# A change to a kernel

A Trainium2 kernel in raw Bass. Each change is traced through the code before it is run; then its result is given, and at the end why.

## The inputs

From the reference program:

~~~python
D_MODEL = 1024
BATCH = 1
SEQ = 512
DEPTH = 1
CHUNK = 64
Q_BLOCK = 128
ROPE_THETA = 10000.0
EPS = 1e-6
GN_EPS = 1e-5
NEG_BIG = -1e30
A_HEADS = 8
A_HEAD_DIM = 64
IDX_HEADS = 8
IDX_DIM = 64
TOPK_MAX = 256
A_WIDTH = A_HEADS * A_HEAD_DIM
R_HEADS = 4
R_QK_DIM = 128
R_V_DIM = 256
R_WIDTH = R_HEADS * R_V_DIM
D_FF = 2816
PLE_DIM = 256
IN_SPLITS = (
    A_HEADS * A_HEAD_DIM,
    A_HEAD_DIM,
    A_HEAD_DIM,
    IDX_HEADS * IDX_DIM,
    IDX_DIM,
    IDX_HEADS,
    R_HEADS * R_QK_DIM,
    R_HEADS * R_QK_DIM,
    R_HEADS * R_V_DIM,
    R_HEADS * R_V_DIM,
    D_MODEL,
    D_MODEL,
)
IN_WIDTH = sum(IN_SPLITS)
N_MIXERS = 4
NORM_EPS = 1e-6
GLA_HEADS = 4
GLA_DK = D_MODEL // 2
GLA_DV = D_MODEL
GLA_RANK = 16
GLA_TAU = 16.0
GLA_CHUNK = 64
GLA_IN = 2 * GLA_DK + 2 * GLA_DV + GLA_RANK
RWKV_HEAD = 64
RWKV_HEADS = D_MODEL // RWKV_HEAD
RWKV_DECAY_RANK = 64
RWKV_A_RANK = 64
RWKV_GATE_RANK = 128
RWKV_GN_EPS = 64e-5
RWKV_SHIFT_MIXES = 6
SB_HEADS = 16
def setup_inputs(seed=0):
    out = dict(first_inputs(seed))
    for name, value in second_inputs(seed + 1).items():
        if name != "x":
            out[name + "_2"] = value
    return out
def setup_inputs(seed=0):
    import zlib
    import numpy as np
    out = dict(_drawn_inputs(seed))
    spreads = {}
    factors = {'ffn1_norm': 3.48,
     'ret_gn': 4.979,
     'ffn2_norm': 3.613,
     'ple_norm': 31.231,
     'l0_gla_out_norm_2': 5.097,
     'l0_norm2_2': 4.155,
     'l0_ffn_conv_b_2': 4.284,
     'final_norm_2': 8.376}
    for name, (base, spread) in spreads.items():
        noise = np.random.default_rng([zlib.crc32(name.encode()), seed]).standard_normal(out[name].shape)
        drawn = base * np.exp(spread * noise) if base else spread * noise
        out[name] = jnp.asarray(drawn.astype(out[name].dtype))
    for name, factor in factors.items():
        out[name] = (out[name] * factor).astype(out[name].dtype)
    return out
~~~

## The kernel

This version passes the check below. Parts that the changes do not touch are left out, as marked.

~~~python
from contextlib import ExitStack
import numpy as np
import concourse.bass as bass
from concourse import mybir
F32 = mybir.dt.float32
F32R = mybir.dt.float32r
I32 = mybir.dt.int32
ALU = mybir.AluOpType
ACT = mybir.ActivationFunctionType
AX_X = mybir.AxisListType.X
P = 128
S = 512
# ... lines 13 to 20 left out
A_HEADS, A_DIM = 8, 64
# ... lines 22 to 24 left out
G_HEADS, G_DK, G_DV, G_RANK, G_TAU = 4, 128, 256, 16, 16.0
# ... lines 26 to 29 left out
TAKEN = -3.0e38
# ... lines 31 to 63 left out
       ("rv", 1),
       ("rq", 2), ("rscore", 1), ("topk", 3, 5),
       ("rk", 2), ("index", 2, 2), ("ry", 1), ("rsq", 1), ("topk", 3, 6),
       ("rg", 2, 0), ("rsum", 1), ("rot", "rq", 2), ("topk", 3, 7),
       ("rg", 2, 1), ("rfin", 1), ("rot", "rk", 2),
       ("rv", 2), ("index", 2, 3), ("topk", 2, 0), ("rlo", 1),
       ("rq", 3), ("rscore", 2), ("index", 1, 0), ("topk", 2, 1),
       ("rk", 3), ("ry", 2), ("rsq", 2), ("index", 1, 1), ("topk", 2, 2), ("topk", 2, 3),
       ("rg", 3, 0), ("index", 1, 2),
       ("rg", 3, 1), ("rsum", 2), ("rot", "rq", 3), ("topk", 2, 4), ("index", 1, 3), ("rfin", 2),
       ("rot", "rk", 3), ("topk", 2, 5),
       ("aq", 0),
       ("rv", 3), ("rot", "aq", 0), ("topk", 2, 6), ("rlo", 2),
       ("aq", 1), ("rscore", 3), ("topk", 2, 7),
       ("aq", 2), ("ry", 3), ("rsq", 3), ("rot", "aq", 1), ("topk", 1, 0),
       ("aq", 3), ("rsum", 3), ("rot", "aq", 2), ("rfin", 3),
       ("gb", 0), ("gate", "gb", 0), ("rot", "aq", 3), ("rlo", 3), ("gate", "ga", 0), ("topk", 1, 1),
       ("ga", 0), ("logits", 3), ("topk", 1, 2), ("topk", 1, 3), ("topk", 1, 4),
       ("wb", 0), ("logits", 0), ("topk", 1, 5), ("probs", 3),
       ("gb", 1), ("attend", 3), ("gate", "gb", 1),
       ("wb", 1), ("logits", 2), ("topk", 1, 6), ("topk", 1, 7), ("probs", 0),
       ("gb", 2), ("attend", 0), ("gate", "gb", 2), ("probs", 2),
       ("wb", 2), ("attend", 2), ("logits", 1), ("probs", 1),
       ("gb", 3), ("attend", 1), ("gate", "gb", 3),
       ("wb", 3),
       ("wa", 0), ("mg", 0), ("ga", 1), ("gate", "ga", 1), ("mg", 1), ("ga", 2), ("gate", "ga", 2), ("wa", 2), ("mg", 2),
       ("ga", 3), ("gate", "ga", 3), ("mg", 3)]
for _m in range(4, KD):
# ... lines 92 to 98 stand in the diff
       ("gsc", 3), ("gt", 1), ("gr", 2), ("gkv", 3), ("gr", 3), ("gout", 3), ("gn", 2), ("gt", 2), ("gt", 3),
       ("gr", 4), ("res", 3), ("gr", 5), ("gn", 3), ("gt", 4), ("gt", 5), ("gr", 6), ("gt", 6), ("gr", 7),
       ("gt", 7)]
GLA += [("gwout", m) for m in range(KD)]
PROJECTS = {"avw": (1, 1), "rv": (2, 2), "rg": (1, 1), "kk": (1, 1), "iq": (1, 1), "rq": (1, 1), "rk": (1, 1),
            "aq": (1, 1), "attend": (0, 1), "wa": (1, 2), "ga": (1, 1), "gb": (1, 1), "wb": (1, 1), "wout": (1, 1),
            "pgate": (1, 1), "pproj": (1, 4), "gva": (3, 4), "alpha": (0, 4), "gk": (1, 1), "gq": (1, 1),
            "gv": (2, 2), "gr": (1, 1), "gout": (0, 2), "gwout": (1, 1)}
GATES = ("rg", "ga", "gb", "pgate", "gr")
ROPE = ("kk", "iq", "aq", "rq", "rk")
class Plan:
    def __init__(self):
        self.slabs = self.tiles = self.mids = 0
        self.release = []
        self.width = []
        self.first = {}
    def up(self, name):
        self.first[name] = (self.slabs, self.tiles)
        for _ in range(2 * KF):
            self.tiles += 1
            self.release.append(("tile", self.tiles))
            self.width.append(SLAB)
        self.slabs += 2 * KF
    def down(self, name):
        self.first[name] = (self.slabs, self.tiles)
        for _ in range(KD):
            self.tiles += 1
            for s in range(DOWN_SLABS - 1):
# ... lines 127 to 132 left out
    def steps(self, name, steps):
        self.first[name] = (self.slabs, self.tiles)
        for step in steps:
# ... lines 136 to 138 left out
            for i in range(slabs):
                self.release.append(("tile", self.tiles))
                self.width.append({"avw": KD * AVW, "gva": min(3, KD - 3 * i) * GVA}.get(step[0], SLAB))
            self.slabs += slabs
def layer_program(nc, A, out):
# ... lines 144 to 150 left out
    plan.steps("gla", GLA)
# ... lines 152 to 154 left out
    with ExitStack() as ctx:
# ... lines 156 to 165 left out
        tmp = sb("tmp", [P, 6, S])
# ... lines 167 to 169 left out
        ones = sb("ones", [P, P])
        cols = sb("cols", [P, NCOLS])
        consts = sb("consts", [P, NCONST])
        eps = sb("eps", [P, 2])
        rstd_tok = sb("rstd_tok", [P, NT])
        small = sb("small", [P, 176])
        gate_t, up_t, sq = tmp[:, 0:2, :], tmp[:, 2:4, :], tmp[:, 4:6, :]
# ... lines 177 to 180 left out
        neg_max, row_sum, row_max, row_inv = (small[:, c:c + 16] for c in (16, 32, 64, 80))
        v_mean = small[:, 56:64]
        top8 = small[:, 168:176]
        head_sq, head_root, head_x, head_rstd = (small[:, c:c + 16] for c in (96, 112, 128, 144))
        ident = consts[:, C_ID:C_ID + P]
        gain_sq, tok_root = small[:, 40:48], small[:, 24:32]
# ... lines 187 to 189 left out
        with ExitStack() as region:
            yr_hi = sb("yr_hi", [P, KD, S], F32R, region)
            yr_lo = sb("yr_lo", [P, KD, S], F32R, region)
            with ExitStack() as inner:
# ... lines 194 to 196 left out
                bias = sb("bias", [P, NT * (NT + 1) // 2 * P], F32, inner)
# ... lines 198 to 215 left out
        with ExitStack() as region:
            gy_hi = sb("gy_hi", [P, KD, S], F32R, region)
            gy_lo = sb("gy_lo", [P, KD, S], F32R, region)
            gcum = sb("gcum", [P, G_HEADS, S], F32, region)
# ... lines 220 to 224 left out
            with ExitStack() as inner:
# ... lines 226 to 230 left out
                gsc = sb("gsc", [P, NT, P], F32, inner)
                gst = sb("gst", [P, 7, G_DV], F32, inner)
                go = sb("go", [P, G_HEADS, NT, G_DV], F32, inner)
# ... lines 234 to 314 left out
        al_ln = sem("al_ln")
        al_ready = sem("al_ready")
        gd_ready = sem("gd_ready")
# ... lines 318 to 332 left out
        gate_steps = [s[1:] if s[0] == "gate" else s for s in MIX + PLE_STEPS + GLA if s[0] in ("rg", "gate", "pgate", "gr")]
# ... lines 334 to 336 left out
                split_steps += [(s, 0), (s, 1)]
            elif s[0] in ("attend", "mg"):
                split_steps += [(s, 0)]
        split_steps += [(("gt", c), 0) for c in range(KD)]
        made_steps = [s for s in split_steps if s[0][0] != "attend"]
        lo_steps = [s for s in split_steps if s[0][0] != "rlo"]
        index_units = {b: A_HEADS * i for i, b in enumerate((3, 2, 1))}
        logit_steps = [s for s in MIX if s[0] == "logits"]
        attend_steps = [s for s in MIX if s[0] == "attend"]
        pt_base = {}
        for s in attend_steps:
            pt_base[s] = sum(2 * (t[1] + 1) for t in attend_steps[:attend_steps.index(s)])
        FFNS = 3
        def nth(steps, step):
            return steps.index(step)
        def gates_before(step):
            before = {"rg": 1, "ga": 1, "gb": 1, "pgate": 2, "gr": 2}[step[0]]
            return before * KF + nth(gate_steps, step)
        tmp_flat = tmp.rearrange("p a b -> p (a b)")
        z_gate, z_up = tmp_flat[:, 0:S + 2], tmp_flat[:, S + 2:2 * S + 4]
        y_gate = [tmp_flat[:, 2 * S + 4:3 * S + 4], tmp_flat[:, 3 * S + 4:4 * S + 4]]
        y_up, conv_v = tmp_flat[:, 4 * S + 4:5 * S + 4], side[:, 0, :]
        TABLES = [(C_INV_A, 0.25, cos_a, None), (C_INV_A, 0.0, sin_a, C_SGN_A),
                  (C_INV_R, 0.25, up_t[:, 0, :], None), (C_INV_R, 0.0, up_t[:, 1, :], C_SGN_R)]
        GATES_FFN = [0, KF + nth(gate_steps, ("pgate", 0)), 2 * KF + len(gate_steps)]
        bias_at = {0: 0, 1: P, 2: 3 * P, 3: 6 * P}
        wts_at = {0: 0, 1: 4 * P, 2: 7 * P, 3: 9 * P}
        probs_at = {3: 0, 0: 8 * S, 2: 0, 1: 6 * S}
        def probs_of(b, hd):
            n = (b + 1) * P
            return probs[:, probs_at[b] + hd * n:probs_at[b] + (hd + 1) * n]
        def state_bank(c):
            at = (c // 2) % 2 * G_DV
            return aux[:, c // 4 * 2 + c % 2, at:at + G_DV]
        def blk(b):
            return slice(b * P, (b + 1) * P)
        def load_count(n):
            return 16 * (n // RING + 1)
        block = ctx.enter_context(nc.Block())
        @block.sync
        def _(sp):
            def load(n, src):
                if n >= RING:
                    sp.wait_ge(lo_ready, n - RING + 1)
                sp.dma_start(w_raw[:, n % RING, 0:plan.width[n]], src).then_inc(raw_loaded[n % RING], 16)
            def load_up(name, w, first=0):
                n0 = plan.first[name][0]
                with sp.Fori(first // RING, 2 * KF // RING) as i:
                    for j in range(RING):
                        sp.wait_ge(lo_ready, i * RING + (n0 + j - RING + 1))
                        sp.dma_start(w_raw[:, (n0 + j) % RING, :], w[i * RING + j]).then_inc(raw_loaded[(n0 + j) % RING], 16)
            def load_down(name, w):
                n0 = plan.first[name][0]
                with sp.Fori(0, 2) as i:
                    for j in range(4 * DOWN_SLABS):
                        width, at = plan.width[n0 + j], (j % DOWN_SLABS) * SLAB
                        sp.wait_ge(lo_ready, i * (4 * DOWN_SLABS) + (n0 + j - RING + 1))
                        sp.dma_start(w_raw[:, (n0 + j) % RING, 0:width],
                                     w[i * 4 + j // DOWN_SLABS][:, at:at + width]).then_inc(raw_loaded[(n0 + j) % RING], 16)
            load(0, A["w_up1"][0])
            sp.dma_start(cols[:, :], A["vectors"]).then_inc(vec_loaded, 16)
            for c in range(KD):
# ... lines 399 to 459 left out
        def _(pool):
            pool.memset(ones[:, :], 1.0).then_inc(consts_set, 1)
            pool.memset(eps[:, 0:1], NORM_EPS).then_inc(consts_set, 1)
            pool.memset(eps[:, 1:2], GN_EPS).then_inc(consts_set, 1)
            def lo_part(slot, width, count):
                pool.wait_ge(hi_ready, count)
                for at in range(0, width, SLAB // 2):
                    part = slice(at, min(at + SLAB // 2, width))
                    ins = pool.tensor_tensor(w_lo[:, slot, part], w_raw[:, slot, part], w_hi[:, slot, part].bitcast(F32), ALU.subtract)
# ... lines 469 to 481 left out
            def rotate(of):
# ... lines 483 to 496 left out
                pool.tensor_tensor(dst, dst, y, ALU.add).then_inc(rope_ready, 1)
# ... lines 498 to 502 left out
            for step in MIX:
# ... lines 504 to 507 left out
                if step[0] == "rv":
                    for i in range(2):
                        pool.wait_ge(mean_ready, 2 * step[1] + i + 1)
                        part, mean = rv[:, step[1] % 2, 2 * i:2 * i + 2, :], v_mean[:, 4 * (step[1] % 2) + 2 * i:4 * (step[1] % 2) + 2 * i + 2]
                        pool.tensor_tensor(part, part, mean.unsqueeze(2).to_broadcast([P, 2, R_V]), ALU.add).then_inc(rv_ready, 1)
                if step[0] == "rlo":
                    for half in range(2):
                        pool.wait_ge(split_hi, nth(split_steps, (step, half)) + 1)
                        c = 2 * step[1] + half
                        pool.tensor_tensor(yr_lo[:, c, :], y_sq[:, half, :], yr_hi[:, c, :].bitcast(F32), ALU.subtract).then_inc(yr_ready, 1)
# ... lines 518 to 531 left out
        def _(act):
# ... lines 533 to 547 left out
            def norm_chunk(k, c, gain, tile=None):
                if tile is not None:
                    act.wait_ge(tile_freed, tile + 1)
                if gain is not None:
                    act.activation(u_hi[:, c, :], h[:, c, :], ACT.Copy, scale=gain).then_inc(u_hi_ready, 1)
# ... lines 553 to 556 left out
            def root_tok(stat):
                act.wait_ge(stat_done, stat)
                act.activation(tok_root[:, 0:NT], aux[:, 0, 0:NT], ACT.Sqrt, bias=eps[:, 0:1], scale=1.0 / D).then_inc(root_ready, 1)
            def root(k):
                act.wait_ge(stat_done, k + 1)
                act.activation(sq[:, 1, :], aux[:, 0, :], ACT.Sqrt, bias=eps[:, 0:1], scale=1.0 / D).then_inc(root_ready, 1)
# ... lines 563 to 582 left out
            def conv_up(f, name):
# ... lines 584 to 586 left out
                def last_tap(part, dst, i2, p):
                    act.wait_ge(tile_freed, i2 * 2 + (t0 + 2 * p + part + 1))
                    act.activation(dst, (z_gate, z_up)[part][:, 2:2 + S], ACT.Identity, scale=conv_col("conv_w2", i2, p, part),
                                   bias=conv_col("conv_b", i2, p, part)).then_inc(conv_tap, 1)
# ... lines 591 to 615 left out
            def ffn_down(name, k, gain):
                n0, t0 = plan.first[name]
                for m in range(KD):
                    if m < KD - 1:
                        split_slabs(n0 + DOWN_SLABS * (m + 1) + RING)
                    if name == "down3" and m == KD - 1:
                        act.wait_ge(sq_ready, SQ[6] + len(POOL_OUT))
                        for c in POOL_OUT:
                            act.activation(h[:, c, :], h[:, c, :], ACT.Copy, scale=col("final_norm_2", c)).then_inc(gained, 1)
                        act.activation(small[:, 4:5], eps[:, 0:1], ACT.Sqrt)
# ... lines 626 to 636 left out
            def table(i):
                dst, scale = TABLES[i][2:]
                act.wait_ge(angle_ready, i + 1)
                act.activation(dst, gate_t[:, 1, :], ACT.Sin, scale=1.0 if scale is None else consts[:, scale:scale + 1]).then_inc(table_ready, 1)
# ... lines 641 to 647 left out
            for c in range(KD):
                act.wait_ge(x_loaded[c], 16)
                act.activation(u_hi[:, c, :], h[:, c, :], ACT.Copy, scale=col("ffn1_norm", c)).then_inc(u_hi_ready, 1)
# ... lines 651 to 662 left out
            for step in MIX:
# ... lines 664 to 675 left out
                elif kind == "index":
                    nk = (step[1] + 1) * P
                    for hd in range(2 * step[2], 2 * step[2] + 2):
# ... lines 679 to 682 left out
                        act.activation(sq[:, j % 2, 0:nk], aux[:, 2 + j % 2, 0:nk], ACT.Relu, scale=A_DIM ** -0.5).then_inc(idx_relu, 1)
# ... lines 684 to 689 left out
                elif kind == "rsum":
                    act.wait_ge(var_ready, step[1] + 1)
                    act.activation(y_sq[:, 1, :], y_sq[:, 0, :], ACT.Sqrt).then_inc(root_ready, 1)
# ... lines 693 to 695 left out
                elif kind == "logits":
                    b, i = step[1], nth(logit_steps, step)
                    act.wait_ge(neg_ready, i + 1)
                    for hd in range(A_HEADS):
                        act.activation(probs_of(b, hd), probs_of(b, hd), ACT.Exp, bias=neg_max[:, 8 * (i % 2) + hd:8 * (i % 2) + hd + 1],
                                       accum_out=row_sum[:, 8 * (i % 2) + hd:8 * (i % 2) + hd + 1]).then_inc(exp_done, 1)
                elif kind == "attend":
# ... lines 703 to 708 left out
                    act.activation(ya_hi[:, :, blk(b)], tmp[:, 0, :].rearrange("p (c q) -> p c q", c=4), ACT.Copy).then_inc(split_hi, 1)
# ... lines 710 to 721 left out
                act.activation(sq[:, m % 2, :], h[:, m, :], ACT.Square).then_inc(sq_ready, 1)
            def gla_hi(c):
                if c < KD - 1:
                    act.wait_ge(u_used, c + 1)
                act.wait_ge(h_updated, c + 1)
                act.activation(u_hi[:, c, :], h[:, c, :], ACT.Copy, scale=small[:, 48 + c:49 + c]).then_inc(u_hi_ready, 1)
            for step in PLE_STEPS:
                n, t = plan.first[step]
                if step[0] == "pgate":
                    m = step[1]
                    if m == KD - 1:
                        for c in range(KD - 1):
                            gla_hi(c)
                    else:
                        split_slabs(n + PROJECTS["pgate"][0] + RING)
                    act.wait_ge(tile_freed, t + 1)
                    if m >= 2:
                        act.wait_ge(h_updated, m - 1)
                    act.activation(aux[:, 2 + m % 2, :], gate_t[:, m % 2, :], ACT.Sigmoid).then_inc(gate_act, 1)
                    if 2 <= m < KD - 1:
                        if m > 2:
                            gla_square(m - 1)
                    elif m == KD - 1:
                        gla_square(KD - 2)
                elif step[1] == 1:
                    gla_square(0)
                    gla_square(1)
                split_slabs(n + PROJECTS[step[0]][0] + RING)
            gla_hi(KD - 1)
            act.dma_start(walpha[0:G_RANK, :], A["w_alpha"]).then_inc(ple_loaded, 16)
            gla_square(KD - 1)
            act.wait_ge(ms2_ready, 1)
            act.activation(tok_root, tok_ms, ACT.Sqrt).then_inc(root_ready, 2)
            for step in GLA:
                kind = step[0]
                n, t = plan.first[step]
                if kind in GATES:
                    split_slabs(n + PROJECTS[kind][0] + RING)
                if kind == "alpha":
                    for c in range(G_HEADS):
                        act.wait_ge(tile_freed, t + c + 1)
                        act.activation(tmp[:, c, :], gcum[:, c, :], ACT.Abs).then_inc(al_ln, 1)
                    for c in range(G_HEADS):
                        act.wait_ge(al_ln, c + 1)
                        act.activation(tmp[:, c, :], tmp[:, c, :], ACT.Exp, scale=-1.0).then_inc(al_ln, 1)
                    for c in range(G_HEADS):
                        act.wait_ge(al_ln, G_HEADS + c + 1)
# ... lines 769 to 775 stand in the diff
                    act.activation(gate_t[:, 1, :], gcum[:, r, :], ACT.Exp, scale=-1.0 / G_TAU).then_inc(ge_ready, 1)
                    act.wait_ge(gd_ready, r + 1)
                    act.activation(up_t[:, 0, :], up_t[:, 0, :], ACT.Exp, scale=1.0 / G_TAU).then_inc(ge_ready, 1)
                elif kind == "gsc":
                    r = step[1]
                    act.wait_ge(gke_done, r + 1)
                    if r:
                        act.wait_ge(gkv_done, 7 * r)
                    act.activation(gket[:, :, :], aux[:, 3, :].rearrange("p (a b) -> p a b", a=NT), ACT.Copy).then_inc(gke_ready, 1)
                elif kind == "gout":
                    r = step[1]
                    for tt in range(NT):
                        act.wait_ge(tile_freed, t + tt // 2 + 1)
                        if NT * r + tt >= 2:
                            act.wait_ge(go_sq, NT * r + tt - 1)
                        act.activation(sq[:, tt % 2, 0:G_DV], go[:, r, tt, :], ACT.Square,
                                       accum_out=head_sq[:, NT * r + tt:NT * r + tt + 1]).then_inc(go_sq, 1)
                    act.wait_ge(go_sq, NT * (r + 1))
                    act.activation(head_root[:, NT * r:NT * (r + 1)], head_sq[:, NT * r:NT * (r + 1)], ACT.Sqrt,
                                   bias=eps[:, 0:1], scale=1.0 / G_DV).then_inc(root_ready, 1)
                elif kind == "gr":
                    act.wait_ge(tile_freed, t + 1)
                    act.activation(gkq[:, step[1] % 2, :], gkq[:, step[1] % 2, :], ACT.Silu).then_inc(gate_act, 1)
                elif kind == "gt":
                    split_to_hi(step, 0, gy_hi[:, step[1], :], up_t[:, step[1] % 2, :])
                elif kind == "gwout":
                    norm_chunk(5, step[1], col("l0_norm2", step[1]), t)
                split_slabs(n + PROJECTS.get(kind, (0, 0))[0] + RING)
# ... lines 804 to 807 left out
            act.activation(small[:, 0:NT], aux[:, :, 0], ACT.Sqrt, bias=eps[:, 0:1], scale=1.0 / D).then_inc(root_ready, 1)
# ... lines 809 to 811 left out
        def _(dve):
            step_no = [0]
            def link(ins):
                step_no[0] += 1
                ins.then_inc(dve_step, 1)
                dve.wait_ge(dve_step, step_no[0])
# ... lines 818 to 825 left out
            def u_lo_chunk(k, c, gain):
                dve.wait_ge(u_hi_ready, KD * k + c + 1)
                dve.scalar_tensor_tensor(u_lo[:, c, :], h[:, c, :], gain, u_hi[:, c, :].bitcast(F32),
                                         ALU.mult, ALU.subtract).then_inc(u_ready, 1)
            def add_squares(total, e, first):
                if first:
                    dve.tensor_copy(total[:, :], sq[:, e % 2, :]).then_inc(sq_added, 1)
                else:
                    dve.wait_ge(sq_added, e)
                    dve.tensor_tensor(total[:, :], total[:, :], sq[:, e % 2, :], ALU.add).then_inc(sq_added, 1)
            def inverse_root(dst, ms, scale, epsilon, x, root):
                link(dve.tensor_scalar(x, ms, scale, epsilon, ALU.mult, ALU.add))
                return newton(dst, x, root)
            def newton(dst, x, root):
                link(dve.reciprocal(root, root))
                link(dve.tensor_tensor(x, x, root, ALU.mult))
                link(dve.tensor_tensor(x, x, root, ALU.mult))
                link(dve.tensor_scalar(x, x, -0.5, 1.5, ALU.mult, ALU.add))
# ... lines 844 to 851 left out
            def rstd_by_token(roots, count, k):
                dve.wait_ge(root_ready, roots)
                link(inverse_root(tok_out[:, 0:NT], aux[:, 0, 0:NT], 1.0 / D, NORM_EPS, tok_ms[:, 0:NT], tok_root[:, 0:NT]))
# ... lines 855 to 859 left out
            def ffn_up(f, name):
                t0 = plan.first[name][1]
                with dve.Fori(0, KF // 2) as i:
                    for b in range(2):
# ... lines 864 to 871 left out
                        dve.tensor_tensor(hid_lo[:, i * 2 + b, :], up_t[:, b, :], hid_hi[:, i * 2 + b, :].bitcast(F32),
                                          ALU.subtract).then_inc(hid_ready, 1)
            def conv_up(f, name):
# ... lines 875 to 885 left out
                def taps(part, y, i2, p):
                    z, c = (z_gate, z_up)[part], 2 * p + part
                    dve.wait_ge(conv_tap, i2 * 2 + (c + 1))
                    dve.scalar_tensor_tensor(y, z[:, 1:1 + S], conv_col("conv_w1", i2, p, part), y, ALU.mult, ALU.add).then_inc(conv_step, 1)
                    dve.wait_ge(conv_step, i2 * 2 + (c + 1))
                    dve.scalar_tensor_tensor(y, z[:, 0:S], conv_col("conv_w0", i2, p, part), y, ALU.mult, ALU.add).then_inc(conv_done, 1)
# ... lines 892 to 897 left out
                def hidden_lo(i2, p):
                    dve.wait_ge(prod_hi, i2 + (f * KF + p + 1))
                    dve.tensor_tensor(hid_lo[:, i2 + p, :], conv_v, hid_hi[:, i2 + p, :].bitcast(F32), ALU.subtract).then_inc(hid_ready, 1)
# ... lines 901 to 917 left out
            def table(i):
# ... lines 919 to 925 left out
                link(dve.tensor_scalar(angle, gate_t[:, 0, :].bitcast(I32), consts[:, inv:inv + 1], None, ALU.mult))
                link(dve.tensor_scalar(turns.bitcast(I32), angle, 1.0 / TWO_PI, quarter, ALU.mult, ALU.add))
                link(dve.tensor_copy(turns, turns.bitcast(I32)))
                for part in (PI_A, PI_B, PI_C):
                    link(dve.scalar_tensor_tensor(angle, turns, -part, angle, ALU.mult, ALU.add))
                link(dve.tensor_scalar(angle, angle, quarter * TWO_PI, PI_MAX, ALU.add, ALU.min))
                dve.tensor_scalar(angle, angle, -PI_MAX, None, ALU.max).then_inc(angle_ready, 1)
            def ffn_down(name, k, gain, half):
                t0 = plan.first[name][1]
                for m in range(KD):
                    dve.wait_ge(tile_done, t0 + m + 1)
                    dve.scalar_tensor_tensor(h[:, m, :], acc[:, (t0 + m) % BANKS, :], half, h[:, m, :],
                                             ALU.mult, ALU.add).then_inc(tile_freed, 1)
# ... lines 939 to 942 left out
            def lo_part(step, half, dst, src, hi):
                dve.wait_ge(split_hi, nth(split_steps, (step, half)) + 1)
                dve.tensor_tensor(dst, src, hi.bitcast(F32), ALU.subtract).then_inc(split_ready, 1)
# ... lines 946 to 956 left out
            link(dve.tensor_copy(sin_r[:, :], up_t[:, 1, :]))
            for step in MIX:
# ... lines 959 to 965 left out
                elif kind == "avt":
                    dve.wait_ge(avt_done, 1)
                    link(dve.tensor_copy(avt[:, :, :], aux[:, 3, 0:NT * AVW].rearrange("p (a b) -> p a b", a=NT)))
                    dve.tensor_scalar(avt[:, :, A_DIM:AVW], avt[:, :, A_DIM:AVW], A_HEADS ** -0.5, None, ALU.mult).then_inc(avt_ready, 1)
                    dve.wait_ge(avt_ready, 1)
                elif kind == "rv":
                    v = rv[:, step[1] % 2, :, :]
                    for i in range(2):
# ... lines 974 to 979 left out
                        link(dve.reduce_sum(mean, part, AX_X))
# ... lines 981 to 991 left out
                elif kind == "index":
                    b = step[1]
                    nk = (b + 1) * P
                    score = bias[:, bias_at[b]:bias_at[b] + nk]
                    for hd in range(2 * step[2], 2 * step[2] + 2):
# ... lines 997 to 1001 left out
                        else:
                            dve.wait_ge(idx_added, j)
                            dve.scalar_tensor_tensor(score, sq[:, j % 2, 0:nk], w, score, ALU.mult, ALU.add).then_inc(idx_added, 1)
                elif kind == "topk":
                    b = step[1]
                    nk = (b + 1) * P
                    score = bias[:, bias_at[b]:bias_at[b] + nk]
                    if step[2] == 0:
                        dve.wait_ge(idx_added, index_units[b] + A_HEADS)
                        link(dve.memset(score[0:CHUNK, nk - CHUNK:nk], NEG_BIG))
                    for _ in range(TOPK // 8 // TOPK_STEPS):
                        link(dve.max(top8, score))
                        link(dve.match_replace(score, top8, score, TAKEN))
                    if step[2] == TOPK_STEPS - 1:
                        link(dve.tensor_scalar(score, score, TAKEN, NEG_BIG, ALU.not_equal, ALU.mult))
# ... lines 1017 to 1023 left out
                elif kind == "rsq":
                    dve.wait_ge(ry_sq, 2 * step[1] + 2)
                    dve.tensor_tensor(ssum[:, :], y_sq[:, 0, :], y_sq[:, 1, :], ALU.add).then_inc(ry_sum, 1)
                elif kind == "rsum":
                    dve.wait_ge(stat_done, 3 + step[1])
                    dve.tensor_scalar(y_sq[:, 0, :], aux[:, 2, :], 1.0 / R_V, GN_EPS, ALU.mult, ALU.add).then_inc(var_ready, 1)
                elif kind == "rfin":
                    r = step[1]
                    dve.wait_ge(root_ready, 3 + r)
                    link(newton(ssum[:, :], y_sq[:, 0, :], y_sq[:, 1, :]))
# ... lines 1034 to 1040 left out
                elif kind == "logits":
                    b, i = step[1], nth(logit_steps, step)
                    nk = (b + 1) * P
                    if b == 0:
                        link(dve.memset(bias[:, 0:P], 0.0))
                        link(dve.memset(bias[0:CHUNK, CHUNK:P], NEG_BIG))
# ... lines 1047 to 1049 left out
                    for hd in range(A_HEADS):
                        j = A_HEADS * i + hd
                        dve.wait_ge(lg_done, j + 1)
                        dve.tensor_tensor_reduce(out=probs_of(b, hd), in0=aux[:, 2 + j % 2, 0:nk], in1=bias[:, bias_at[b]:bias_at[b] + nk],
                                                 scale=A_DIM ** -0.5, scalar=TAKEN, op0=ALU.add, op1=ALU.max,
# ... lines 1055 to 1057 left out
                elif kind == "probs":
# ... lines 1059 to 1062 left out
                    link(dve.reciprocal(row_inv[:, at:at + 8], row_sum[:, at:at + 8]))
                    for hd in range(A_HEADS):
                        dve.tensor_scalar(probs_of(b, hd), probs_of(b, hd), row_inv[:, at + hd:at + hd + 1], None, ALU.mult).then_inc(p_ready, 1)
                elif kind == "attend":
                    b = step[1]
                    dve.tensor_copy(tmp[:, 0, :], bank).then_inc(tile_freed, 1)
                    dve.wait_ge(tile_freed, t + 1)
                    lo_part(step, 0, ya_lo[:, :, blk(b)], tmp[:, 0, :].rearrange("p (c q) -> p c q", c=4), ya_hi[:, :, blk(b)])
# ... lines 1071 to 1079 left out
                elif kind == "mg":
# ... lines 1081 to 1084 left out
                    link(dve.tensor_tensor(x, x, up_t[:, 0, :], ALU.mult))
                    dve.tensor_tensor(x, x, branch_b[m % 4], ALU.add).then_inc(split_in, 1)
                    lo_part(step, 0, mg_lo[:, m, :], x, mg_hi[:, m, :])
                elif kind == "wout":
                    m = step[1]
                    dve.tensor_tensor(h[:, m, :], bank, h[:, m, :], ALU.add).then_inc(tile_freed, 1)
# ... lines 1091 to 1094 left out
            link(dve.tensor_tensor(small[:, 48:48 + KD], cols[:, COL["final_norm"]:COL["final_norm"] + KD],
                                   cols[:, COL["l0_norm1"]:COL["l0_norm1"] + KD], ALU.mult))
            link(dve.tensor_tensor(gain_sq, cols[:, COL["final_norm"]:COL["final_norm"] + KD],
                                   cols[:, COL["final_norm"]:COL["final_norm"] + KD], ALU.mult))
            for c in range(2):
                dve.wait_ge(p_split, c + 1)
                dve.wait_ge(plain_copied, c + 1)
                dve.tensor_tensor(p_lo[:, c, :], aux[:, 2 + c, :], p_hi[:, c, :].bitcast(F32), ALU.subtract).then_inc(hid_ready, 1)
            rstd_by_token(8, 4, 3)
            def ple_add(m):
                dve.wait_ge(gate_act, gates_before(("pgate", m)) + 1)
                gate = aux[:, 2 + m % 2, :]
                link(dve.tensor_tensor(gate, gate, proj[:, m, :], ALU.mult))
                dve.tensor_tensor(h[:, m, :], h[:, m, :], gate, ALU.add).then_inc(h_updated, 1)
            def gla_lo(c):
                dve.wait_ge(u_hi_ready, KD * 4 + c + 1)
                dve.scalar_tensor_tensor(u_lo[:, c, :], h[:, c, :], small[:, 48 + c:49 + c], u_hi[:, c, :].bitcast(F32),
                                         ALU.mult, ALU.subtract).then_inc(u_ready, 1)
            def ple_squares(m):
# ... lines 1114 to 1117 left out
                else:
                    dve.wait_ge(sq_added, SQ[4] + m)
                    total, total2 = (ssum[:, :], ssum2) if m == KD - 1 else (aux[:, 0, :], aux[:, 1, :])
                    dve.tensor_tensor(total, aux[:, 0, :], sq[:, m % 2, :], ALU.add)
                    dve.scalar_tensor_tensor(total2, sq[:, m % 2, :], gain_sq[:, m:m + 1], aux[:, 1, :], ALU.mult, ALU.add).then_inc(sq_added, 1)
# ... lines 1123 to 1153 left out
            link(dve.tensor_scalar(a_tok, aux[:, 0, 0:NT], 1.0 / D, NORM_EPS, ALU.mult, ALU.add))
            link(dve.tensor_scalar(small[:, 12:12 + NT], a_tok, NORM_EPS, None, ALU.mult))
            dve.scalar_tensor_tensor(x_tok, aux[:, 0, NT:2 * NT], 1.0 / D, small[:, 12:12 + NT], ALU.mult, ALU.add).then_inc(ms2_ready, 1)
            dve.wait_ge(root_ready, 10)
            link(newton(tok_out, tok_ms, tok_root))
            link(dve.tensor_copy(rstd_tok[:, :], tok_out[:, 0:NT]))
            keep = ssum
            for step in GLA:
                kind = step[0]
                n, t = plan.first[step]
                bank = acc[:, t % BANKS, :]
                if kind in PROJECTS:
                    dve.wait_ge(tile_done, t + 1)
                if kind == "gva":
                    for tt in range(NT):
                        bank = acc[:, (t + tt) % BANKS, :]
                        if tt == 2:
                            spread_diag(0, tok_out[:, 0:NT])
                            spread_diag(1, tok_out[:, NT:2 * NT]).then_inc(diag_ready, 1)
                        dve.wait_ge(tile_done, t + tt + 1)
                        dve.tensor_scalar(alow_k[:, tt, :], bank[:, G_DV:GVA], rstd_tok[:, tt:tt + 1], None, ALU.mult)
                        dve.tensor_scalar(gvt[:, 0, tt, :], bank[:, 0:G_DV], rstd_tok[:, tt:tt + 1], None, ALU.mult).then_inc(tile_freed, 1)
                    dve.wait_ge(alow_turned, 1)
                    dve.tensor_copy(alow_t[0:G_RANK, :], aux[0:G_RANK, 3, :]).then_inc(alow_ready, 1)
                    dve.wait_ge(rstd_spread, 3)
                    link(dve.tensor_copy(rstd[:, :], aux[:, 1, :]))
                    dve.tensor_copy(gres, aux[:, 2, :]).then_inc(rstd_ready, 1)
                    dve.wait_ge(rstd_ready, 5)
                    link(dve.memset(keep[:, :], 1.0))
                    link(dve.memset(keep[:, 0:S:CHUNK], 0.0))
                elif kind == "alpha":
                    for c in range(G_HEADS):
                        dve.wait_ge(tile_done, t + c + 1)
# ... lines 1187 to 1196 stand in the diff
                elif kind in ("gk", "gq"):
                    dve.tensor_tensor(gkq[:, 1 if kind == "gq" else 0, :], bank, rstd[:, :], ALU.mult).then_inc(tile_freed, 1)
                elif kind == "gv":
                    for i in range(2):
                        dve.wait_ge(tile_done, t + i + 1)
                        dve.tensor_tensor(gvt[:, step[1] % 2, 2 * i:2 * i + 2, :], acc[:, (t + i) % BANKS, :].rearrange("p (a b) -> p a b", a=2),
                                          rstd_tok[:, 2 * i:2 * i + 2].unsqueeze(2).to_broadcast([P, 2, G_DV]), ALU.mult).then_inc(tile_freed, 1)
# ... lines 1204 to 1210 stand in the diff
                    dve.wait_ge(ge_ready, 3 * r + 2)
                    dve.scalar_tensor_tensor(gqd[:, :], gkq[:, 1, :], G_DK ** -0.5, gate_t[:, 0, :], ALU.mult, ALU.mult)
                    dve.tensor_tensor(gki[:, :], gkq[:, 0, :], gate_t[:, 1, :], ALU.mult)
                    dve.wait_ge(ge_ready, 3 * r + 3)
                    dve.tensor_tensor(up_t[:, 1, :], gkq[:, 0, :], up_t[:, 0, :], ALU.mult).then_inc(gqk_ready, 1)
                elif kind == "gsc":
                    r = step[1]
                    dve.wait_ge(gs_done, r + 1)
                    for e in range(2):
                        rows = slice(e * CHUNK, (e + 1) * CHUNK)
                        link(dve.tensor_scalar(gsc[rows, :, rows], aux[rows, 2, 0:NT * CHUNK].rearrange("p (a b) -> p a b", a=NT),
                                               -SCORE_MAX, SCORE_MAX, ALU.max, ALU.min))
                        ins = dve.tensor_tensor(gsc[rows, :, rows], gsc[rows, :, rows], consts[rows, C_MASK:C_MASK + CHUNK].unsqueeze(1).to_broadcast([CHUNK, NT, CHUNK]), ALU.mult)
                    ins.then_inc(gsc_ready, 1)
                elif kind == "gkv":
                    r = step[1]
                    for n in range(7):
                        kv = state_bank(n)
                        dve.wait_ge(gkv_done, 7 * r + (4 if n < 4 else 7))
                        if n == 0:
                            dve.tensor_copy(gst[:, 0, :], kv).then_inc(gst_ready, 1)
                        else:
                            end = n * CHUNK + CHUNK - 1
                            dve.wait_ge(gst_ready, 7 * r + n)
                            dve.scalar_tensor_tensor(gst[:, n, :], gst[:, n - 1, :], gate_t[:, 0, end:end + 1], kv, ALU.mult, ALU.add).then_inc(gst_ready, 1)
                elif kind == "gout":
                    r = step[1]
                    for i in range(2):
                        dve.wait_ge(tile_done, t + i + 1)
                        dve.tensor_copy(go[:, r, 2 * i:2 * i + 2, :], acc[:, (t + i) % BANKS, :].rearrange("p (a b) -> p a b", a=2)).then_inc(tile_freed, 1)
                elif kind == "gn":
# ... lines 1242 to 1244 left out
                    link(inverse_root(head_rstd[:, four], head_sq[:, four], 1.0 / G_DV, NORM_EPS, head_x[:, four], head_root[:, four]))
                    for tt in range(NT):
                        ins = dve.tensor_scalar(go[:, r, tt, :], go[:, r, tt, :], head_rstd[:, NT * r + tt:NT * r + tt + 1], None, ALU.mult)
                    ins.then_inc(gon_ready, 1)
                elif kind == "gr":
                    if step[1] == 0:
                        dve.wait_ge(gqk_ready, G_HEADS)
# ... lines 1252 to 1259 left out
                elif kind == "gwout":
                    m = step[1]
                    dve.tensor_tensor(h[:, m, :], bank, h[:, m, :], ALU.add).then_inc(tile_freed, 1)
# ... lines 1263 to 1267 left out
            link(dve.tensor_scalar(small[:, 8:8 + NT], aux[:, :, 0], 1.0 / D, NORM_EPS, ALU.mult, ALU.add))
            link(newton(rstd_tok[:, :], small[:, 8:8 + NT], small[:, 0:NT]))
# ... lines 1270 to 1276 left out
        def _(pe):
# ... lines 1278 to 1292 left out
            def sums(k):
                pe.wait_ge(sq_added, SQ[k + 1])
                claim(0)
                if k in SPREAD:
                    for i, total in enumerate((ssum, ssum2) if k == 4 else (ssum,)):
                        for tt in range(NT):
                            last = pe.matmul(aux[:, 0, i * NT + tt:i * NT + tt + 1], total[:, blk(tt)], ones[:, 0:1], start=True, stop=True)
                else:
                    last = pe.matmul(aux[:, 0, :], ones[:, :], ssum[:, :], start=True, stop=True)
# ... lines 1302 to 1304 left out
            def spread(k):
                pe.wait_ge(diag_ready, SPREAD.index(k) + 1)
                for i in range(2 if k == 4 else 1):
                    last = pe.matmul(aux[:, 1 + i, :], ones[:, :], sq[:, i, :], start=True, stop=True)
# ... lines 1309 to 1324 left out
            def final_sums():
                pe.wait_ge(sq_added, SQ[7] - 1)
                for tt in range(NT):
                    pe.matmul(aux[:, tt, 0:1], ssum[:, blk(tt)], ones[:, 0:1], start=True, stop=False)
                pe.wait_ge(sq_ready, SQ[7])
                for tt in range(NT):
                    last = pe.matmul(aux[:, tt, 0:1], sq[:, (SQ[7] - 1) % 2, blk(tt)], ones[:, 0:1], start=False, stop=True)
# ... lines 1332 to 1334 left out
                for i in range(2):
                    pe.matmul(acc[:, i, :], ones[:, :], diag, start=True, stop=True).then_inc(out_spread, 1)
# ... lines 1337 to 1384 left out
            for step in MIX:
# ... lines 1386 to 1443 left out
                elif kind == "rsum":
# ... lines 1445 to 1447 left out
                    pe.matmul(aux[:, 2, :], ones[:, :], ssum[:, :], start=True, stop=True).then_inc(stat_done, 1)
# ... lines 1449 to 1487 left out
                    fm_tile(t, [(n, b) for b in range(KD)], yr_hi, yr_lo)
                elif kind == "wout":
                    fm_tile(t, [(n, b) for b in range(KD)], mg_hi, mg_lo,
                            (lambda c: (split_ready, nth(lo_steps, (("mg", c), 0)) + 1)) if step[1] == 0 else None)
            ffn_up(2, "up2")
            ffn_down(1, "down2")
            for step in PLE_STEPS:
                n, t = plan.first[step]
                if step[0] == "pgate":
                    fm_tile(t, [(n, b) for b in range(KD)], u_hi, u_lo, (lambda c: (u_ready, KD * 3 + c + 1)) if step[1] == 0 else None,
                            (lambda: spread(3)) if step[1] == 1 else None, u_used if step[1] == KD - 1 else None)
                    if step[1] == 0:
                        sums(3)
                else:
                    pe.wait_ge(hid_ready, 2 * KF + 2)
                    for i in range(4):
                        fm_tile(t + i, [(n, 2 * i), (n, 2 * i + 1)], p_hi, p_lo)
            def turn_alow():
                pe.wait_ge(tile_freed, plan.first[("gva", 0)][1] + NT)
                for tt in range(NT):
                    last = pe.transpose(aux[0:G_RANK, 3, blk(tt)], alow_k[:, tt, :], ident)
                last.then_inc(alow_turned, 1)
                free_when[3] = (alow_ready, 1)
                spread(4)
            for step in GLA:
                kind = step[0]
                n, t = plan.first[step]
                if kind == "gva":
# ... lines 1516 to 1522 stand in the diff
                                free_bank(t + tt)
                            o = acc[:, (t + tt) % BANKS, 0:GVA]
                            if tt == 0:
                                pe.wait_ge(u_ready, KD * 4 + k + 1)
                            pe.matmul(o, u_lo[:, k, blk(tt)], w_hi[:, slot, columns], start=k == 0, stop=False)
                            pe.matmul(o, u_hi[:, k, blk(tt)], w_lo[:, slot, columns], start=False, stop=False)
                            last = pe.matmul(o, u_hi[:, k, blk(tt)], w_hi[:, slot, columns], start=False, stop=k == KD - 1)
                            if k == KD - 1:
                                last.then_inc(tile_done, 1)
                elif kind == "alpha":
                    pe.wait_ge(alow_ready, 1)
                    pe.wait_ge(ple_loaded, 32)
                    for c in range(G_HEADS):
                        free_bank(t + c)
                        pe.matmul(acc[:, (t + c) % BANKS, :], walpha[0:G_RANK, blk(c)], alow_t[0:G_RANK, :], start=True, stop=True).then_inc(tile_done, 1)
                elif kind == "gv":
                    token_tiles(t, n, G_DV, 2, 4)
                elif kind in ("gk", "gq", "gr"):
                    fm_tile(t, [(n, b) for b in range(KD)], u_hi, u_lo, None, turn_alow if step == ("gk", 0) else None)
                elif kind == "gsc":
                    r = step[1]
                    pe.wait_ge(gqk_ready, r + 1)
                    claim(3)
                    for tt in range(NT):
                        last = pe.transpose(aux[:, 3, blk(tt)], up_t[:, 1, blk(tt)], ident)
                    last.then_inc(gke_done, 1)
                    free_when[3] = (gke_ready, r + 1)
                    claim(2)
# ... lines 1551 to 1556 left out
                elif kind == "gkv":
                    r = step[1]
                    pe.wait_ge(gke_ready, r + 1)
                    pe.wait_ge(tile_freed, plan.first[("gv", r)][1] + 2 if r else plan.first[("gva", 0)][1] + NT)
# ... lines 1561 to 1567 left out
                elif kind == "gout":
                    r = step[1]
                    pe.wait_ge(gsc_ready, r + 1)
                    for tt in range(NT):
# ... lines 1572 to 1574 left out
                        last = pe.matmul(o, gsc[:, tt, :], gvt[:, r % 2, tt, :], start=True, stop=True)
# ... lines 1576 to 1583 left out
                elif kind == "gt":
# ... lines 1585 to 1587 left out
                    for tt in range(NT):
                        last = pe.transpose(aux[:, 2 + c % 2, blk(tt)], go[:, c // 2, tt, blk(c % 2)], ident)
# ... lines 1590 to 1622 left out
def kernel(**inputs):
# ... lines 1624 to 1639 left out
    for step in MIX:
# ... lines 1641 to 1650 left out
    gq, gk, gv, gr, glow = (g_in[:, i:j] for i, j in ((0, 512), (512, 1024), (1024, 2048), (2048, 3072), (3072, 3088)))
    gt = {"gq": _blocks(gq), "gk": _blocks(gk), "gr": _blocks(gr), "gwout": _blocks(a["l0_gla_w_out_2"])}
    gla = []
    for step in GLA:
        if step[0] == "gv":
            gla += list(_halves(gv[:, step[1] * G_DV:(step[1] + 1) * G_DV]))
        elif step[0] in gt:
# ... lines 1658 to 1670 left out
    arrays = {
# ... lines 1672 to 1684 left out
        "w_gva": _moving(np.concatenate([gv[:, 0:G_DV], glow], 1)),
# ... lines 1686 to 1700 left out
~~~

## The check

Each version is built for the chip and then run in the instruction-level simulator with its race detector on. The run must end, and the outputs must be finite and agree with the reference within bounds. A version can fail by a data race, a semaphore race, a deadlock, NaN or inf, wrong values, a read of memory that it has not written, or a refusal by the build. The simulator fills memory that was never written with NaN and refuses most reads of bytes that still belong to an earlier tile. The race detector takes semaphore waits and drains, with what follows from them, as order. Queue order serves between TensorE's matmuls and transposes, except in the row-tile case below; on another engine it does not order a compute instruction's write after an earlier compute instruction's read, whatever the distance. It also counts as data races, when nothing orders them, two engines on one PSUM bank and 32-partition quadrant, reads included; two matmuls from different row tiles of one tiling mode into one bank and quadrant; and two Pool instructions in which different Q7 cores both read or both write the same 16 partitions, the cores being counted from each operand's start partition. A wait on an engine's compute instruction covers its earlier compute instructions. Most reads of SBUF or PSUM bytes last written under another tensor's name are refused, padding included.

## Change 1, to the kernel above

~~~diff
--- before.py
+++ after.py
@@ -92,7 +92,7 @@
     MIX += [("gb", _m), ("gate", "gb", _m), ("wb", _m), ("ga", _m), ("gate", "ga", _m)] + ([("wa", _m)] if _m % 2 == 0 else []) + [("mg", _m)]
 MIX += [("wout", m) for m in range(KD)]
 PLE_STEPS = [("pgate", 0), ("pgate", 1), ("pproj", 0), ("pproj", 1)] + [("pgate", m) for m in range(2, KD)]
-GLA = [("gva", 0), ("gk", 0), ("alpha",), ("gq", 0), ("cum",), ("gpre", 0), ("gv", 1), ("gsc", 0),
+GLA = [("gva", 0), ("gk", 0), ("alpha",), ("gq", 0), ("cum", 0), ("gpre", 0), ("cum", 1), ("cum", 2), ("gv", 1), ("cum", 3), ("gsc", 0),
        ("res", 0), ("gk", 1), ("gkv", 0), ("gq", 1), ("gout", 0), ("gpre", 1), ("gv", 2), ("gsc", 1), ("res", 1),
        ("gk", 2), ("gkv", 1), ("gq", 2), ("gout", 1), ("gn", 0), ("gpre", 2), ("gv", 3), ("gsc", 2), ("res", 2),
        ("gk", 3), ("gkv", 2), ("gq", 3), ("gout", 2), ("gn", 1), ("gpre", 3), ("gr", 0), ("gr", 1), ("gt", 0),
@@ -769,7 +769,7 @@
                         act.activation(tmp[:, c, :], tmp[:, c, :], ACT.Ln, bias=ones[:, 0:1]).then_inc(al_ln, 1)
                 elif kind == "gpre":
                     r = step[1]
-                    act.wait_ge(al_ready, G_HEADS)
+                    act.wait_ge(al_ready, r + 1)
                     if r:
                         act.wait_ge(gst_ready, 7 * r)
                     act.activation(gate_t[:, 0, :], gcum[:, r, :], ACT.Exp, scale=1.0 / G_TAU).then_inc(ge_ready, 1)
@@ -1187,10 +1187,10 @@
                         dve.tensor_scalar(gcum[:, c, :], acc[:, (t + c) % BANKS, :], col("b_alpha", c), None, ALU.add).then_inc(tile_freed, 1)
                     dve.memset(gsc[:, :, :], 0.0)
                 elif kind == "cum":
-                    for c in range(G_HEADS):
-                        dve.wait_ge(al_ln, 2 * G_HEADS + c + 1)
-                        link(dve.scalar_tensor_tensor(tmp[:, c, :], gcum[:, c, :], 0.0, tmp[:, c, :], ALU.min, ALU.subtract))
-                        dve.tensor_tensor_scan(gcum[:, c, :], keep[:, :], tmp[:, c, :], 0.0, ALU.mult, ALU.add).then_inc(al_ready, 1)
+                    c = step[1]
+                    dve.wait_ge(al_ln, 2 * G_HEADS + c + 1)
+                    link(dve.scalar_tensor_tensor(tmp[:, c, :], gcum[:, c, :], 0.0, tmp[:, c, :], ALU.min, ALU.subtract))
+                    dve.tensor_tensor_scan(gcum[:, c, :], keep[:, :], tmp[:, c, :], 0.0, ALU.mult, ALU.add).then_inc(al_ready, 1)
                 elif kind == "res":
                     for c in (2 * step[1], 2 * step[1] + 1):
                         dve.scalar_tensor_tensor(h[:, c, :], h[:, c, :], col("final_norm", c), gres, ALU.mult, ALU.mult)
@@ -1204,7 +1204,7 @@
                 elif kind == "gpre":
                     r = step[1]
                     cum = gcum[:, r, :].rearrange("p (n c) -> p n c", c=CHUNK)
-                    dve.wait_ge(al_ready, G_HEADS)
+                    dve.wait_ge(al_ready, r + 1)
                     dve.tensor_tensor(up_t[:, 0, :].rearrange("p (n c) -> p n c", c=CHUNK), cum[:, :, CHUNK - 1:CHUNK].to_broadcast([P, S // CHUNK, CHUNK]),
                                       cum, ALU.subtract).then_inc(gd_ready, 1)
                     dve.wait_ge(tile_freed, plan.first[("gq", r)][1] + 1)
@@ -1516,7 +1516,7 @@
                     for k in range(KD):
                         slot, columns = (n + k // 3) % RING, slice(k % 3 * GVA, (k % 3 + 1) * GVA)
                         slabs_ready(n + k // 3)
-                        if k == 6:
+                        if k == 5:
                             sums(4)
                         for tt in range(NT):
                             if k == 0:
~~~

### Trace

1. The diff, hunk by hunk:
   - GLA list: `("cum",)` becomes `("cum", 0)`, placed before `("gpre", 0)`. `("cum", 1)` and `("cum", 2)` come after `("gpre", 0)`, and `("cum", 3)` after `("gv", 1)`.
   - ACT gpre: the wait on `al_ready` falls from 4 to r+1. It guards writes of `gate_t[:, 0, :]`, `gate_t[:, 1, :]` and `up_t[:, 0, :]`.
   - DVE cum: one head per step, touching `tmp[:, c, :]`, `gcum[:, c, :]`, `al_ln` and `al_ready`.
   - DVE gpre: the wait on `al_ready` falls from 4 to r+1. It guards the write of `up_t[:, 0, :]`.
   - PE gva: `sums(4)` moves from k == 6 to k == 5. It touches aux bank 0, `sq_added` and `stat_done`.

2. List and slabs. No cum step is in PROJECTS, so by the printed table it has no slabs and no tiles. ACT runs `split_slabs(n + 0 + RING)` after each cum step. The slab body is left out, but the bound advances only with n, so a repeated call at one n asks for nothing new. `plan.first` is keyed by step, and the four cum keys differ. No other printed line names the old `("cum",)`. This place closes.

3. Count of `al_ready`. Each cum step increments once: cum 0 gives 1, cum 1 gives 2, cum 2 gives 3, cum 3 gives 4. gpre 0 waits for 1 and uses `gcum[:, 0, :]`, which that scan wrote. gpre 1 waits for 2, and by then DVE has issued all four. As for head r of `gcum`, the new thresholds are right. The semaphore has one incrementing engine in one queue, so no different increment can meet the wait.

4. Where the cum inputs live. The kernel has `gate_t, up_t, sq = tmp[:, 0:2, :], tmp[:, 2:4, :], tmp[:, 4:6, :]`. Therefore:
   - `tmp[:, 0, :]` is `gate_t[:, 0, :]`
   - `tmp[:, 1, :]` is `gate_t[:, 1, :]`
   - `tmp[:, 2, :]` is `up_t[:, 0, :]`
   - `tmp[:, 3, :]` is `up_t[:, 1, :]`

   In alpha, ACT fills exactly these four with Abs, Exp and Ln. `al_ln` counts 1 to 4, 5 to 8 and 9 to 12. The old cum step used up all four before any gpre write. Does the new order still do so?

5. DVE, first trip. cum 0 waits `al_ln >= 9`, which covers the Ln of head 0 only. It reads and rewrites tmp 0 and scans into `gcum[:, 0, :]`. gpre 0 then waits `al_ready >= 1`, its own increment, and writes `up_t[:, 0, :]`, that is tmp 2. The Ln of head 2 on ACT reads and writes tmp 2 and gives `al_ln` 11. DVE has seen 9. Does any wait between alpha and here reach 11? DVE alpha waits on `tile_done`, from PE. DVE gq 0 waits on `tile_done` of the gq tile, which depends on PE and weight slabs. ACT splits the slabs up to RING ahead after earlier steps, so the printed bounds give no dependence on Ln of head 2. Nothing orders the DVE write of tmp 2 against the ACT Ln of tmp 2. The Trainium skill's overview says the engines run in parallel and are ordered only by semaphores. This is a data race.

6. ACT in gpre 0. It is issued after all four Ln instructions. It waits `al_ready >= 1` and writes tmp 0. cum 0 has finished with tmp 0, because its producer was linked and the scan gave the increment, so that write is ordered. It then writes tmp 1 with Exp of `gcum[:, 0, :]`. DVE reads tmp 1 in cum 1 only after `ge_ready >= 2` in gpre 0, so that read is ordered but gets the wrong data: the decay factor instead of the softplus term. The Exp into `up_t[:, 0, :]` likewise replaces tmp 2, and DVE's `up_t[:, 1, :]` product replaces tmp 3. Heads 1, 2 and 3 would be scanned from foreign numbers, so values would also be wrong.

7. Further orders after gpre 0. DVE increments `gqk_ready` to 1 with the write of `up_t[:, 1, :]`. PE at gsc 0 waits `gqk_ready >= 1` and runs four transposes that read `up_t[:, 1, blk(tt)]`. cum 3 on DVE now writes `tmp[:, 3, :]`, the same bytes, after gv 1. Its only printed waits before that are `al_ln >= 12` and the `tile_done` waits of gv 1. PE may issue the transposes once gv 1's matmuls are done, while DVE is still copying them out, and no wait in cum 3 names `gke_done`. So the DVE write of tmp 3 races with the PE reads. Similarly cum 1 writes tmp 1 after gki on DVE read it. DVE's `ge_ready` waits do not cover that read, and queue order does not order a write after an earlier read. The linked cum write thus has another unordered neighbour unless a later wait covers gki. None comes before it.

8. `sums(4)` at k == 5. PE waits for `sq_added` at SQ[5] before the k = 5 matmuls, one turn earlier than before. Can that stop the run? The final squares need `h` chunk 7, the pgate 7 tile already issued on PE, and ACT's `gla_square(7)`. ACT's prior split at pgate 7 asks for slabs up to the bound n + 1 + RING, whose slot predecessor is pgate 7's own slab. None of that needs gva's k = 5. The slab helper bodies are left out, but the printed chain forms no cycle. The two-bank spread later still waits on `diag_ready`. This place closes as far as the printed lines go.

9. Weighing. Finite wrong heads 1 to 3 are certain from step 6, but they only show when outputs are compared at the end. The unordered pairs of steps 5 and 7 exist on every schedule, because no semaphore joins them, and the race detector meets at least one of them during the run. The magnitudes are not certain to overflow to inf beforehand. The forecast is a data race over `tmp` between DVE's gpre and cum writes and the accesses of ACT or PE.

Verdict before the run: it fails with a data race (chance of passing: 2 in 100).

### Result

The version failed with a data race.

~~~text
RaceCondition: Single-core race (core 0)
WRITE(tmp) without proper synchronization with prior op WRITE(tmp) which is Activation instruction #558, but this WRITE is only synchronized with Activation instructions through #556.
Prior Instruction I-2649 : ACT Activation wait:S[al_ln]>=7 out=[dt.float32@tmp_set+1024:[[3072, 128], [1, 512]]] in=[dt.float32@tmp_set+1024:[[3072, 128], [1, 512]], dt.float32@ones_set:[[128, 128], [1, 1]], 1, 0] func=ActivationFunctionType.Ln  update:S[al_ln]++1
Current Instruction I-4595 : DVE TensorTensor wait:S[al_ready]>=1 out=[dt.float32@tmp_set+1024:[[3072, 128], [1, 512]]] in=[dt.float32@gcum_set+63:[[2048, 128], [64, 8], [0, 64]], dt.float32@gcum_set:[[2048, 128], [1, 512]]] op=AluOpType.subtract  update:S[gd_ready]++1
~~~

## Trying a fix

Step 5 found this: `tmp_set+1024` is tmp 2, Activation #558 is head 2's Ln, and #556 is head 0's, all that `al_ln` 9 covers. All four softplus terms must be consumed before `("gpre", 0)`; `gcum` can hold the differences, which also cures steps 6 and 7.

~~~diff
--- before.py
+++ after.py
@@ -1189,7 +1189,11 @@
                 elif kind == "cum":
                     c = step[1]
-                    dve.wait_ge(al_ln, 2 * G_HEADS + c + 1)
-                    link(dve.scalar_tensor_tensor(tmp[:, c, :], gcum[:, c, :], 0.0, tmp[:, c, :], ALU.min, ALU.subtract))
-                    dve.tensor_tensor_scan(gcum[:, c, :], keep[:, :], tmp[:, c, :], 0.0, ALU.mult, ALU.add).then_inc(al_ready, 1)
+                    if c == 0:
+                        for j in range(G_HEADS):
+                            dve.wait_ge(al_ln, 2 * G_HEADS + j + 1)
+                            link(dve.scalar_tensor_tensor(gcum[:, j, :], gcum[:, j, :], 0.0, tmp[:, j, :], ALU.min, ALU.subtract))
+                    else:
+                        dve.wait_ge(al_ready, c)
+                    dve.tensor_tensor_scan(gcum[:, c, :], keep[:, :], gcum[:, c, :], 0.0, ALU.mult, ALU.add).then_inc(al_ready, 1)
                 elif kind == "res":
                     for c in (2 * step[1], 2 * step[1] + 1):
~~~

Cum 0 now waits for `al_ln` 12 and finishes every read of `tmp` before its `al_ready` increment, so both gpre writers follow all Ln instructions. The later scans touch only `gcum` and `keep`, and the counts 1 to 4 stay. New risks are the scan in place over equal addresses, a use of `keep` in a left-out line, and `sums(4)` one turn earlier; all look small. Chance of passing: 87 in 100.

The patched version passed the check.

The run confirms the cure (patched version not run on a chip). "must be consumed" holds only while the softplus terms stay in `tmp`. The patch gives up part of the overlap: `("gpre", 0)` again follows the `Ln` and the subtraction of all four heads, and the scans of heads 1 to 3 alone move past it. The new `dve.wait_ge(al_ready, c)` and the earlier `sums(4)` passed along but were not tested alone.

## Why change 1 failed

A buffer may be written under another alias only once each earlier access is ordered before the write: against another engine here by a semaphore, as the overview page says, and in this check also against DVE's own earlier reads. Before the change the single cum step waited for the last `Ln` and used up all four heads, and gpre stood behind it.

A chip would compute wrong values too: by the code gpre 0 also overwrites inputs that the later cum steps need, so heads 1 to 3 go wrong even on a lucky order (not run).

The trace in hindsight. Step 5 decided it: it names the pair that the message reports, with the count seen and the count needed.

Step 7 has a false statement: "Its only printed waits before that are `al_ln >= 12` and the `tile_done` waits". The `link` waits on `dve_step` in cum 1 and cum 2, and `ge_ready >= 3` in gpre 0, also stand before it. None of them covers PE's transposes, so its finding stands. Step 6 misnames what replaces tmp 1: with `scale=-1.0 / G_TAU` it is the reciprocal of the decay factor, which stands in tmp 0; that the data is foreign stays true. In step 9 "Finite" is not supported, since step 6 bounds no magnitude.

The result settles step 5's doubt about a hidden order through gq 0. Step 6's wrong values and step 7's further pairs were not shown by a run. The patched version has none of them, because after cum 0 no cum step touches `tmp`. Its pass also bears out step 8: `sums(4)` at k == 5 does not stop the run. Steps 2, 5 and 8 rested partly on left-out slab helper lines.

To carry over. When a per-head loop is split and later steps are moved between its trips with lowered waits, list every buffer those steps write and check under all its alias names whether it still holds inputs of the remaining heads, or is still being read or written by an instruction that nothing orders before the write. Do the same for the writes of the later trips.
